# A change to a kernel

A Trainium2 kernel in raw Bass. Each change is traced through the code before it is run; then its result is given, and at the end why.

## The inputs

From the reference program:

~~~python
D_MODEL = 1024
BATCH = 1
SEQ = 256
DEPTH = 2
HEAD_DIM = 64
A_HEADS = 4
IDX_HEADS = 8
IDX_DIM = 64
DSA_TOPK_MAX = 256
DSA_IDX_SCALE = (IDX_HEADS ** -0.5) * (IDX_DIM ** -0.5)
B_HEADS = 4
MOBA_BLOCK = 256
MOBA_TOPK = 3
MOBA_Q_CHUNK = 64
C_HEADS = 8
Q_BLOCK = 128
D_FF = 2816
ROPE_THETA = 10000.0
RMS_EPS = 1e-6
A_WIDTH = A_HEADS * HEAD_DIM
B_WIDTH = B_HEADS * HEAD_DIM
C_WIDTH = C_HEADS * HEAD_DIM
MIX_WIDTH = A_WIDTH + B_WIDTH + C_WIDTH
IN_SIZES = (A_WIDTH, HEAD_DIM, HEAD_DIM, IDX_HEADS * IDX_DIM, IDX_DIM, IDX_HEADS,
            B_WIDTH, B_WIDTH, B_WIDTH,
            C_WIDTH, C_WIDTH, C_WIDTH, C_HEADS, C_WIDTH)
IN_WIDTH = sum(IN_SIZES)
POOL_WIDTH = 512
POOL_WINDOWS = (2, 4, 8, 16)
POOL_GROUPS = len(POOL_WINDOWS)
POOL_GROUP_DIM = POOL_WIDTH // POOL_GROUPS
GLA_HEADS = 4
GLA_DK = 64
GLA_DV = 128
GLA_KEY_WIDTH = GLA_HEADS * GLA_DK
GLA_VAL_WIDTH = GLA_HEADS * GLA_DV
GLA_GATE_RANK = 16
GLA_GATE_TAU = 16.0
GLA_CHUNK = 64
MLA_HEADS = 8
def setup_inputs(seed=0):
    out = dict(first_inputs(seed))
    for name, value in second_inputs(seed + 1).items():
        if name != "x":
            out[name + "_2"] = value
    return out
def setup_inputs(seed=0):
    import zlib
    import numpy as np
    out = dict(_drawn_inputs(seed))
    spreads = {}
    factors = {'a_q_norm': 3.562,
     'a_k_norm': 3.149,
     'b_q_norm': 3.802,
     'b_k_norm': 4.117,
     'c_q_norm': 3.568,
     'c_k_norm': 3.326,
     'norm_post_mix_2': 2.733,
     'norm_post_ffn_2': 3.663,
     'pool_scale_2': 3.296,
     'gla_norm_2': 5.078,
     'mla_q_norm_2': 8.0,
     'mla_kv_norm_2': 8.0}
    for name, (base, spread) in spreads.items():
        noise = np.random.default_rng([zlib.crc32(name.encode()), seed]).standard_normal(out[name].shape)
        drawn = base * np.exp(spread * noise) if base else spread * noise
        out[name] = __import__('jax').numpy.asarray(drawn.astype(out[name].dtype))
    for name, factor in factors.items():
        out[name] = (out[name] * factor).astype(out[name].dtype)
    return out
~~~

## The kernel

This version passes the check below. Parts that the changes do not touch are left out, as marked.

~~~python
from contextlib import ExitStack
import math
import numpy as np
import concourse.bass as bass
from concourse import mybir
F32 = mybir.dt.float32
F32R = mybir.dt.float32r
BF16 = mybir.dt.bfloat16
I32 = mybir.dt.int32
U32 = mybir.dt.uint32
ALU = mybir.AluOpType
ACT = mybir.ActivationFunctionType
AX_X = mybir.AxisListType.X
P = 128
SEQ, D, DEPTH = 256, 1024, 2
TT = SEQ // P
KC = D // P
F = 2816
STEPS = F // 256
EPS = 1e-6
NEG = -1e30
RING = 3
STATS_FFN, STATS_MIX = 6, 0
# ... lines 24 to 34 left out
def column_parts(widths):
    out, c0 = [], 0
    for n in widths:
        out += [(c0, n, k, kc) for k, kc in ([(0, 8)] if n <= 256 else [(0, 4), (4, 4)])]
# ... lines 39 to 42 left out
def groups_of(parts):
    cols = sorted({c for c, *_ in parts})
    return [(cols.index(c), k + kc == 8) for c, _, k, kc in parts]
# ... lines 46 to 92 left out
def ffn_parts(gate, gate0, up, up0, down, l):
    out = []
    for j in range(STEPS):
        out += [(gate, l, 0, KC, gate0 + 256 * j, 256), (up, l, 0, KC, up0 + 256 * j, 256)]
    for q in range(KC // 2):
        out += [(down, l, k * P, kc, 256 * q, 256) for k, kc in ((0, 8), (8, 8), (16, 6))]
    return out
def program_parts():
    parts, stages = [], []
    for l in range(DEPTH):
        for tag in ("f1", "mix", "f2"):
            stages.append((tag, l, len(parts)))
            if tag == "mix":
                parts += [("w_in", l, k * P, kc, c, n) for c, n, k, kc in WIN1]
                parts += [("w_out", l, k * P, kc, c, n) for c, n, k, kc in WOUT1]
# ... lines 108 to 110 left out
    for l in range(DEPTH):
        stages.append(("mix2", l, len(parts)))
        parts += [("w_in_2", l, k * P, kc, c, n) for c, n, k, kc in WIN2]
# ... lines 114 to 117 left out
        parts += [("w_o_2", l, k * P, kc, c, n) for c, n, k, kc in WO2]
# ... lines 119 to 121 left out
PARTS, STAGES = program_parts()
# ... lines 123 to 136 left out
def build(nc, w, out):
    with ExitStack() as ctx:
# ... lines 139 to 151 left out
        rows = sb("rows", [P, TT, D])
# ... lines 153 to 156 left out
        stat = sb("stat", [P, 212])
# ... lines 158 to 162 left out
        small1 = sb("small1", [P, DEPTH, SMALL1_W])
        small2 = sb("small2", [P, SMALL2_W])
        ps = ctx.enter_context(nc.psum_tensor("ps", [P, 8, 512], F32))
        g_tmp, u_tmp = ffn_tmp[:, 0:512], ffn_tmp[:, 512:1024]
        def cst(name):
            a, n = CONST_AT[name]
            return const[:, a:a + n]
        ident = cst("ident")
        ones_col = cst("ones")[:, 0:KC]
        ang = rows[:, 1, 0:32].rearrange("p (t n) -> p t n", t=TT)
        turns = rows[:, 1, 32:64].rearrange("p (t n) -> p t n", t=TT)
        rope2_ang = rows[:, 1, 64:128].rearrange("p (x t n) -> p x t n", x=2, t=TT)
        def sem(name):
            return ctx.enter_context(nc.semaphore(name))
        raw_in = [sem(f"raw_in{i}") for i in range(RING)]
        high_ready, low_ready, part_used = sem("high_ready"), sem("low_ready"), sem("part_used")
        const_in, tables_in, gains_in, setup_done = sem("const_in"), sem("tables_in"), sem("gains_in"), sem("setup_done")
        x_in = [sem(f"x_in{i}") for i in range(2)]
        small1_in, small2_in, pos_in = sem("small1_in"), sem("small2_in"), sem("pos_in")
# ... lines 182 to 188 stand in the diff
        out_ready, out_done = sem("out_ready"), sem("out_done")
        pT_before = [0, 1, 3, 4, 6, 7, 9, 10, 12]
        S = {n: sem(n) for n in (
            "post_mean", "post_root", "turn_done", "thi_ready", "tlo_ready", "rows_ready", "gmean", "groot",
            "proj_ready", "normed", "rope_ready", "cqk_ready", "qkT_done", "qkT_ready",
            "idx_done", "relu_ready", "idx_used", "mask_ready", "absz_ready", "ln_ready", "logf_ready",
            "cum_done", "aug_ready", "scores_done", "max_ready", "exp_ready", "pT_done", "pT_ready", "o_done",
            "o_ready", "poolT_done", "poolT_ready", "poolY_done", "poolY_ready", "a1T_done", "a1T_ready",
            "gz_done", "cums_done", "exps_ready", "decayed_ready", "gT_done", "gT_ready", "att_done", "att_ready",
            "kv_done", "state_ready", "go_done", "go_ready", "gla_done", "gla_ready", "branch_used", "branch_hi", "branch_lo",
            "up_ready", "kfull_ready", "qT_ready", "kT_ready", "gsq_ready", "pT2_ready", "gate_ready", "gated")}
        mixer_sems = list(S.values())
        block = ctx.enter_context(nc.Block())
        def n_of(i):
            return PARTS[i][3] * PARTS[i][5]
        def view(buf, i):
            _, _, _, kc, _, n = PARTS[i]
            return buf[:, i % RING, 0:kc * n].rearrange("p (k n) -> p k n", k=kc)
# ... lines 207 to 213 left out
        def split_lo(dve, i):
            if i >= NP_:
                return
            dve.wait_ge(high_ready, i + 1)
            s, n = i % RING, n_of(i)
            nc.vector.tensor_tensor(w_lo[:, s, 0:n], raw[:, s, 0:n], w_hi[:, s, 0:n].bitcast(F32),
                                    ALU.subtract).then_inc(low_ready, 1)
        def wait_chunk(engine, s, c):
# ... lines 222 to 227 left out
            elif tag == "mix2":
# ... lines 229 to 232 left out
            elif c % 2:
                engine.wait_ge(part_used, i0 + 2 * STEPS + 3 * (c // 2) + 3)
# ... lines 235 to 246 left out
        def region(a, shape):
# ... lines 248 to 251 left out
            elif len(shape) == 3:
# ... lines 253 to 269 left out
        proj2 = region(0, (TT, 2736))
        gates = region(5472, (TT, 3 * D))
        merged = rows
        pyT, gyT = region(11616, (4, SEQ)), region(12640, (4, SEQ))
        attm = region(13664, (2, 4, P))
        gla_o = region(14688, (TT, 512))
        pdT, q_dec, k_inv = region(15712, (4, SEQ)), region(15712, (TT, 256)), region(16224, (TT, 256))
        k_end = region(16736, (TT, 256))
        la, la_t = region(17248, (TT, 256)), region(17760, (TT, 256))
        a1T = region(18272, (256,))
        decay = region(18528, (2, 4))
        e_up, e_down, e_end = ffn_tmp[:, 0:512], ffn_tmp[:, 512:1024], region(17760, (512,))
        q_decT, k_invT = (ffn_tmp[:, 512 * x:512 * x + 512].rearrange("p (a b) -> p a b", a=2) for x in range(2))
        state = region(12640, (2, 3, P))
        qf = proj2[:, :, 0:768]
        k_full = proj2[:, :, 768:1536]
        v2 = proj2[:, :, 1536:2048]
        mla_qT, mla_kT = region(15712, (8, SEQ)), region(11616, (8, SEQ))
        mla_o = ffn_tmp[:, 0:1024].rearrange("p (t n) -> p t n", t=TT)
# ... lines 289 to 295 stand in the diff
        w_idx = stat[:, 192:208].rearrange("p (t n) -> p t n", t=TT)
        def head_gain(l):
            return small1[:, l, 0:384].rearrange("p (a b) -> p a b", a=6)
        def neg_max(b):
            return stat[:, 144 + 8 * (b % 4):148 + 8 * (b % 4)]
        def row_sum(b):
            return stat[:, 148 + 8 * (b % 4):152 + 8 * (b % 4)]
        def p_buf(b):
            return region(13664 + 1024 * (b % 2), (4, SEQ))
        def pT_buf(b, kt):
            return proj2[:, b % 2, 512 * kt:512 * kt + 512]
        def slot_of(i):
            return (i % 2) * 2 + i // 2
        def score_bank(b, i, n):
            return ps[:, 2 * (b % 2) + i % 2, (i // 2) * SEQ:(i // 2) * SEQ + n]
        def score_all(b, n):
            return ps[:, 2 * (b % 2):2 * (b % 2) + 2, :].rearrange("p b (c n) -> p b c n", c=2)[:, :, :, 0:n]
        def row_block(bl, t):
            if bl < 3:
# ... lines 315 to 351 left out
        QK_UNITS = [((12, 13), ("cqk_ready", 1), 0), ((14, 15), ("cqk_ready", 1), 1), ((3, 4), ("rope_ready", 1), 2),
# ... lines 353 to 378 left out
        def matmul_pair(bank, w_h, w_l, hl, start, stop):
            nc.tensor.matmul(ps[:, bank, :], w_h, hl.rearrange("p x n -> p (x n)"), start=start, stop=False, skip_group_check=True)
            return nc.tensor.matmul(ps[:, bank, 0:SEQ], w_l, hl[:, 0, :], start=False, stop=stop, skip_group_check=True)
        @block.tensor
        def _(pe):
            due = Due()
            def part_ready(i):
                pe.wait_ge(low_ready, i + 1)
            def stats_sum(bank):
                pe.wait_ge(acc_ready, due("acc_ready"))
                for t in range(TT):
                    m = nc.tensor.matmul(ps[:, bank, t:t + 1], acc[:, t * P:(t + 1) * P], ones_col[:, 0:1], start=True,
                                         stop=True, skip_group_check=True)
                m.then_inc(sum_done, 1)
            def to_rows(bank, col):
                for t in range(TT):
                    m = nc.tensor.matmul(ps[:, bank, SEQ + t * P:SEQ + (t + 1) * P], col[:, t:t + 1].to_broadcast([P, P]), ident,
                                         start=True, stop=True, skip_group_check=True)
                m.then_inc(bcast_done, 1)
            def ffn(i0, post_norm):
                x0 = due("xlo_ready", KC) - KC
                u0 = due("up_free", 2 * STEPS) - 2 * STEPS
                h0 = due("hidlo_ready", STEPS) - STEPS
                for p in range(2 * STEPS):
                    i = i0 + p
                    part_ready(i)
                    if p >= 3:
                        pe.wait_ge(up_free, u0 + p - 2)
# ... lines 407 to 422 stand in the diff
                for q in range(KC // 2):
                    if q == 1:
                        pe.wait_ge(up_free, u0 + 2 * STEPS)
                    for n, (k0, kc) in enumerate(((0, 8), (8, 8), (16, 6))):
                        i = i0 + 2 * STEPS + 3 * q + n
                        part_ready(i)
                        hi, lo = view(w_hi, i), view(w_lo, i)
                        for c in range(2):
                            for k in range(kc):
                                if q == 0 and c == 0 and (k0 + k) % 2 == 0:
                                    pe.wait_ge(hidlo_ready, h0 + (k0 + k) // 2 + 1)
                                m = matmul_pair(down_bank(2 * q + c), hi[:, k, c * P:(c + 1) * P], lo[:, k, c * P:(c + 1) * P],
                                                hid_hl[:, k0 + k, :, :], k0 + k == 0, k0 + k == FF - 1)
                            if n == 2 and c == 0:
                                m.then_inc(chunk_done, 1)
# ... lines 438 to 445 stand in the diff
                    pe.wait_ge(*ready[t])
                    for c in range(n):
                        m = nc.tensor.transpose(ps[:, bank + c // 2, (c % 2) * SEQ + t * P:(c % 2) * SEQ + (t + 1) * P],
                                                src[:, t, o + c * P:o + (c + 1) * P], ident)
                        if t == TT - 1 and (c % 2 == 1 or c == n - 1):
                            m.then_inc(S["turn_done"], 1)
            def whole_x(c):
                return x_hi(c), x_lo(c)
            def branch_x(c):
                return (b_hl[:, c, 0, :], b_hl[:, c, 1, :]) if c < 2 else (x_hi(3 + c), x_lo(3 + c))
            def project(i, banks, chunks, o=0, opens=True, closes=True, free=None, ready=None, x=whole_x, between=None):
                part_ready(i)
                if free is not None:
                    pe.wait_ge(*free)
                n_all = PARTS[i][5]
                hi, lo = view(w_hi, i), view(w_lo, i)
                for t in range(TT):
                    if t == 1 and between is not None:
                        between()
                    for c0 in range(0, n_all, 512):
                        n = min(512, n_all - c0)
                        for c in range(chunks):
                            if t == 0 and c0 == 0 and ready is not None and ready(o + c) is not None:
                                pe.wait_ge(*ready(o + c))
                            a_hi, a_lo = x(o + c)
                            m = matmul3(banks(t, c0, n), a_hi[:, t * P:(t + 1) * P], a_lo[:, t * P:(t + 1) * P], hi[:, c, c0:c0 + n], lo[:, c, c0:c0 + n],
                                        opens and c == 0, closes and c == chunks - 1)
                m.then_inc(part_used, 1)
            def pair_bank(m):
                return lambda t, c0, n: ps[:, 4 + 2 * (m % 2) + t, 0:n]
            def project_group(i0, parts, m, x0, between=None):
                (g, last), (_, _, c, kc) = groups_of(parts)[m], parts[m]
# ... lines 478 to 487 stand in the diff
                part_ready(i)
                hi, lo = view(w_hi, i), view(w_lo, i)
                last = m == 3 or parts is WO2 and m == 2
                for n in range(n_all // P):
                    c = c0 // P + n
                    if between is not None and n == n_all // 256:
                        between()
                    if n in held:
                        pe.wait_ge(*held[n])
                    if last and c >= 4:
                        pe.wait_ge(read[0], read[1] + c - 3)
                    for k in range(kc):
                        if n == 0 and ready is not None and k % 2 == 0:
                            pe.wait_ge(S["tlo_ready"], ready + k // 2 + 1)
                        hs = (hi[:, k, n * P:(n + 1) * P], lo[:, k, n * P:(n + 1) * P])
                        mk = m_hl[:, k0 + k, :, :]
                        nc.tensor.matmul(mixer_out(c), hs[0], mk[:, 0, :], start=m == 0 and k == 0, stop=False, skip_group_check=True)
                        nc.tensor.matmul(mixer_out(c), hs[0], mk[:, 1, :], start=False, stop=False, skip_group_check=True)
                        mm = nc.tensor.matmul(mixer_out(c), hs[1], mk[:, 0, :], start=False, stop=last and k == kc - 1, skip_group_check=True)
                    if last and n < n_all // P - 1:
# ... lines 508 to 547 left out
            def mixer1(s, i0):
# ... lines 549 to 551 left out
                x0 = due("xlo_ready", KC) - KC
                due("root_ready")
                def qk_turn(u):
                    blks, ready, bank = QK_UNITS[u]
                    pe.wait_ge(S[ready[0]], ready[1])
                    for x, bl in enumerate(blks):
                        for t in range(TT):
                            tr = nc.tensor.transpose(ps[:, bank, x * SEQ + t * P:x * SEQ + (t + 1) * P], row_block(bl, t), ident)
# ... lines 560 to 633 left out
                def after_part(m):
# ... lines 635 to 666 left out
                    if m == 14:
                        pe.wait_ge(S["proj_ready"], 7)
                        turn([(S["gated"], 1), (S["gated"], 2)], 4, mixed, o=4 * P, bank=4)
# ... lines 670 to 674 left out
                for m in range(len(WIN1)):
                    project_group(i0, WIN1, m, x0, lambda: within_part(m))
# ... lines 677 to 680 left out
                project_out(i0 + 15, WOUT1, 0, 0, held={0: (S["tlo_ready"], 2), 2: (S["proj_ready"], 8)}, between=turn_a1)
                scores(6)
                weigh(5)
                project_out(i0 + 15, WOUT1, 1, between=lambda: turn_p(6))
                turn([(S["o_ready"], 6)] * 2, 2, mixed, bank=3)
# ... lines 686 to 691 left out
                project_out(i0 + 15, WOUT1, 2, 2, between=turn_b1)
                weigh(7)
                turn([(S["o_ready"], 8)] * 2, 2, mixed, o=2 * P, bank=3)
                project_out(i0 + 15, WOUT1, 3, 3, read=(h_ready, H_BEFORE[s]))
            def mixer2(s, l, i0):
# ... lines 697 to 699 left out
                x0 = due("xlo_ready", KC) - KC
                due("root_ready")
# ... lines 702 to 793 left out
                for m in range(len(WIN2)):
                    project_group(i0, WIN2, m, x0)
# ... lines 796 to 800 left out
                for m in range(2):
                    project(k + m, pair_bank(m), 4, x=branch_x, ready=lambda c: None if c % 2 else (S["branch_lo"], c // 2 + 1), free=(S["proj_ready"], 11 + m))
                pe.wait_ge(S["tlo_ready"], 3)
                for m in range(2):
                    project(k + 2 + m, pair_bank(m), 3, free=(S["branch_used"], m + 1))
                project(k + 4, lambda t, c0, n: ps[:, 2 * t + c0 // 512, 0:n], 2, 3)
                pe.wait_ge(S["branch_lo"], 3)
                project(k + 5, pair_bank(0), 4, x=branch_x, free=(S["up_ready"], 2))
# ... lines 809 to 819 left out
                project(k + 6, pair_bank(1), 4, x=branch_x, free=(S["up_ready"], 4))
# ... lines 821 to 830 left out
                project(k + 7, pair_bank(0), 4, 4, ready=lambda c: None if c % 2 else (S["tlo_ready"], 4 + (c - 4) // 2))
                project(k + 8, pair_bank(1), 4, 4, between=turn_first)
                k += 9
                project_out(k, WO2, 0, 5, held={2: (S["branch_used"], 6)})
                turn([(S["branch_used"], 6)] * 2, 4, merged, o=4 * P, bank=2)
# ... lines 836 to 838 left out
                stats_sum(STATS_MIX)
                pe.wait_ge(root_ready, due("root_ready"))
                to_rows(STATS_MIX, post)
            pe.wait_ge(const_in, 16)
            pe.wait_ge(setup_done, 2)
            for s, (tag, l, i0) in enumerate(STAGES):
                if tag == "mix":
                    mixer1(s, i0)
                elif tag == "mix2":
# ... lines 848 to 851 left out
        def _(act):
            due = Due()
            def next_x(s, c, wait=True):
                if wait:
                    act.wait_ge(h_ready, due("h_ready"))
# ... lines 857 to 861 left out
            def turned_hi(mdue, n, gain, dst, o=0, bank=0):
                for c in range(n):
                    if c % 2 == 0:
                        act.wait_ge(S["turn_done"], mdue("turn_done"))
                    m = nc.scalar.activation(dst[:, o + c, 0, :], ps[:, bank + c // 2, (c % 2) * SEQ:(c % 2 + 1) * SEQ], ACT.Copy,
# ... lines 867 to 876 left out
            def ffn(s, i0, post_norm):
                due("root_ready")
                for p in range(2 * STEPS):
                    split_hi(act, i0 + p + 3)
                    if p % 2 == 0:
                        act.wait_ge(scaled_ready, due("scaled_ready"))
                        nc.scalar.activation(g_tmp, g_tmp, ACT.Silu).then_inc(silu_ready, 1)
                    else:
                        act.wait_ge(hid_ready, due("hid_ready"))
# ... lines 886 to 890 left out
                for q in range(KC // 2):
                    split_hi(act, i0 + 2 * STEPS + 3 * q + 3)
                    split_hi(act, i0 + 2 * STEPS + 3 * q + 4)
                    for c in (2 * q, 2 * q + 1):
                        if post_norm:
                            act.wait_ge(h_ready, due("h_ready"))
# ... lines 897 to 901 left out
                    if q < KC // 2 - 1:
                        split_hi(act, i0 + 2 * STEPS + 3 * q + 5)
                        if post_norm:
                            for c in (2 * q, 2 * q + 1):
                                post_gain(s, c, gained[:, c, :])
                if post_norm:
                    for c in (KC - 2, KC - 1):
                        post_gain(s, c, gained[:, c, :])
                    due("root_ready")
# ... lines 911 to 914 left out
                split_hi(act, i0 + 2 * STEPS + 14)
# ... lines 916 to 925 left out
            def evacuate(i0, parts, m, dst, kinds, dst2=None):
                (g, last), (c0, n, _, _) = groups_of(parts)[m], parts[m]
                if not last:
                    return
                act.wait_ge(part_used, i0 + m + 1)
                if g == 0:
                    act.wait_ge(root_ready, due("root_ready"))
                for a, b, func in kinds:
# ... lines 934 to 936 left out
                    for t in range(TT):
                        d = dst2[:, t, a - GATES:b - GATES] if dst2 is not None and a >= GATES else dst[:, t, a:b]
                        e = nc.scalar.activation(d, ps[:, 4 + 2 * (g % 2) + t, a - c0:b - c0], func, scale=rstd[:, t:t + 1])
                e.then_inc(S["proj_ready"], 1)
            def mixer1(s, l, i0):
# ... lines 942 to 950 left out
                def qk_copy(u):
                    blks, _, bank = QK_UNITS[u]
# ... lines 953 to 955 left out
                    if blks[0] >= 12:
                        x = blks[0] // 16
                        e = nc.scalar.activation(dst, ps[:, bank, 0:n], ACT.Copy, scale=c_gain[:, x:x + 1])
                    else:
                        e = nc.scalar.copy(dst, ps[:, bank, 0:n])
# ... lines 961 to 1003 left out
                def after_part(m):
                    last = groups_of(WIN1)[m][1]
# ... lines 1006 to 1034 left out
                    if m == 14:
                        turned_hi(mdue, 4, ones_col, m_hl, o=4, bank=4)
# ... lines 1037 to 1058 left out
                turned_hi(mdue, 2, ones_col, m_hl, bank=3)
# ... lines 1060 to 1062 left out
                turned_hi(mdue, 2, ones_col, m_hl, o=2, bank=3)
# ... lines 1064 to 1067 left out
            def mixer2(s, l, i0):
# ... lines 1069 to 1146 left out
                turned_hi(mdue, 4, ones_col, m_hl, o=4, bank=2)
# ... lines 1148 to 1155 left out
                due("root_ready")
# ... lines 1157 to 1176 left out
            for s, (tag, l, i0) in enumerate(STAGES):
                if tag == "mix":
                    mixer1(s, l, i0)
                elif tag == "mix2":
# ... lines 1181 to 1184 left out
        def _(dve):
            due = Due()
            chain = [0]
            def step(ins):
                chain[0] += 1
                ins.then_inc(dve_step, 1)
                dve.wait_ge(dve_step, chain[0])
            def inverse_root(mdue, dst, sums_, n):
                nc.vector.tensor_scalar(dst, sums_, 1 / n, EPS, ALU.mult, ALU.add).then_inc(S["gmean"], 1)
                dve.wait_ge(S["groot"], mdue("groot"))
            def next_x_lo(s, c):
                dve.wait_ge(xhi_ready, due("xhi_ready"))
                nc.vector.scalar_tensor_tensor(x_lo(c), h[:, c, :], gains[:, s, c:c + 1], x_hi(c).bitcast(F32), ALU.mult,
                                               ALU.subtract).then_inc(xlo_ready, 1)
            def add_square(c):
                dve.wait_ge(sq_ready, due("sq_ready"))
                if c == 0:
                    return
                m = nc.vector.tensor_tensor(acc, squares[:, 0, :] if c == 1 else acc, squares[:, c, :], ALU.add)
                if c == KC - 1:
                    m.then_inc(acc_ready, 1)
                else:
                    step(m)
# ... lines 1208 to 1230 stand in the diff
                    pair = gained[:, 2 * q:2 * q + 2, :]
                    for _ in range(2):
                        dve.wait_ge(gained_ready, due("gained_ready"))
                    step(nc.vector.tensor_tensor(pair, pair, row_b.unsqueeze(1).to_broadcast([P, 2, SEQ]), ALU.mult))
                    nc.vector.tensor_tensor(h[:, 2 * q:2 * q + 2, :], h[:, 2 * q:2 * q + 2, :], pair,
                                            ALU.add).then_inc(out_ready if last else h_ready, 1)
                    if q and not last:
                        next_x_lo(s + 1, 2 * q - 2)
                        next_x_lo(s + 1, 2 * q - 1)
                if not last:
                    next_x_lo(s + 1, KC - 2)
                    next_x_lo(s + 1, KC - 1)
                    for c in range(KC):
                        add_square(c)
            def turned_lo(mdue, n, gain, dst, o=0, bank=0):
                for c in range(n):
                    if c % 2 == 0:
                        dve.wait_ge(S["thi_ready"], mdue("thi_ready"))
                    m = nc.vector.scalar_tensor_tensor(dst[:, o + c, 1, :], ps[:, bank + c // 2, (c % 2) * SEQ:(c % 2 + 1) * SEQ],
# ... lines 1250 to 1252 left out
            def ffn(s, i0, post_norm_):
                def both(dst, p):
                    dve.wait_ge(part_used, i0 + p + 1)
                    b = pair_banks(p)
                    taken = STEPS * FFN_BEFORE[s] + p // 2
                    if taken and p % 2 == 0:
                        dve.wait_ge(hid_ready, taken)
                    elif taken:
                        dve.wait_ge(hidlo_ready, taken)
                    return nc.vector.tensor_reduce(dst.rearrange("p (f n) -> p f n", f=2), ps[:, b:b + 2, :].rearrange("p b (x n) -> p b n x", x=2),
                                                   AX_X, ALU.add).then_inc(up_free, 1)
                def scaled_gate(j):
                    dve.wait_ge(up_free, 2 * STEPS * FFN_BEFORE[s] + 2 * j + 1)
                    g2 = g_tmp.rearrange("p (f n) -> p f n", f=2)
                    nc.vector.tensor_tensor(g2, g2, row_b.unsqueeze(1).to_broadcast([P, 2, SEQ]), ALU.mult).then_inc(scaled_ready, 1)
                def hidden(j):
                    dve.wait_ge(up_free, 2 * STEPS * FFN_BEFORE[s] + 2 * j + 2)
                    dve.wait_ge(silu_ready, due("silu_ready"))
                    nc.vector.tensor_tensor(u_tmp, g_tmp, u_tmp, ALU.mult).then_inc(hid_ready, 1)
                def hidden_lo(j):
                    dve.wait_ge(hidhi_ready, due("hidhi_ready"))
                    nc.vector.tensor_tensor(hid_hl[:, 2 * j:2 * j + 2, 1, :], u_tmp.rearrange("p (f n) -> p f n", f=2),
                                            hid_hl[:, 2 * j:2 * j + 2, 0, :].bitcast(F32), ALU.subtract).then_inc(hidlo_ready, 1)
                both(g_tmp, 0)
                token_roots(STATS_FFN)
                due("root_ready")
                split_lo(dve, i0 + 3)
                both(u_tmp, 1)
                row_factor(STATS_FFN)
                scaled_gate(0)
                split_lo(dve, i0 + 4)
                hidden(0)
                for j in range(1, STEPS):
                    both(g_tmp, 2 * j)
                    hidden_lo(j - 1)
                    scaled_gate(j)
                    split_lo(dve, i0 + 2 * j + 3)
                    both(u_tmp, 2 * j + 1)
                    hidden(j)
                    split_lo(dve, i0 + 2 * j + 4)
                    if s == 0 and j == 1:
                        rope2_angles()
# ... lines 1295 to 1301 stand in the diff
                        wait_chunk(dve, s, c)
                        m = nc.vector.tensor_reduce(t, ps[:, b, :].rearrange("p (x n) -> p n x", x=2), AX_X, ALU.add)
                        if post_norm_:
                            m.then_inc(h_ready, 1)
                            if c >= 2:
                                add_square(c - 2)
                            continue
# ... lines 1309 to 1315 stand in the diff
                                add_square(c - 1)
                                add_square(c)
# ... lines 1318 to 1325 stand in the diff
            def attend(batches):
                nb = len(batches)
                for i in range(nb + 2):
                    if i < nb:
                        b = batches[i]
                        dve.wait_ge(S["scores_done"], i + 1)
                        mx = neg_max(i)
                        step(nc.vector.tensor_reduce(mx.rearrange("p (a b) -> p a b", a=2), score_all(i, b["nk"]), AX_X, ALU.max))
                        nc.vector.tensor_scalar(mx, mx, -b["scale"], None, ALU.mult).then_inc(S["max_ready"], 1)
                    if 1 <= i <= nb:
                        b = batches[i - 1]
                        for kt in range(b["qt"] + 1):
                            dve.wait_ge(S["pT_done"], pT_before[i - 1] + kt + 1)
                            nc.vector.tensor_copy(pT_buf(i - 1, kt), ps[:, 4 + kt, :]).then_inc(S["pT_ready"], 1)
                    if i >= 2:
                        b = batches[i - 2]
                        dve.wait_ge(S["o_done"], i - 1)
                        r_inv = row_sum(i - 2)
                        step(nc.vector.reciprocal(r_inv, r_inv))
# ... lines 1345 to 1348 left out
            def mixer1(s, l, i0):
# ... lines 1350 to 1353 left out
                token_roots(STATS_MIX)
                due("root_ready")
                def head_means(heads_):
                    n = 2 * heads_
                    dve.wait_ge(S["gsq_ready"], mdue("gsq_ready", 2))
                    step(nc.vector.tensor_reduce(group_ss[:, 0:n], ffn_tmp[:, 0:64 * n].rearrange("p (h n) -> p h n", n=64), AX_X, ALU.add))
                    nc.vector.tensor_scalar(group_rs[:, 0:n], group_ss[:, 0:n], 1 / 64, EPS, ALU.mult, ALU.add).then_inc(S["gmean"], 1)
# ... lines 1361 to 1373 left out
                def add_index(u):
# ... lines 1375 to 1377 left out
                    for x, hd in enumerate(hds):
                        base_ = negmask[:, SEQ - nk:SEQ] if (u % 4, x) == (0, 0) else score[:, qt, 0:nk]
                        ins = nc.vector.scalar_tensor_tensor(score[:, qt, 0:nk], relu_r[:, u % 2, x, 0:nk], w_idx[:, qt, hd:hd + 1],
                                                             base_, ALU.mult, ALU.add)
# ... lines 1382 to 1433 left out
                def after_part(m):
                    if m in (1, 7):
                        head_means(8)
                    if m == 5:
                        head_means(5)
                        nc.vector.tensor_scalar(w_idx, proj[:, :, I_W:I_W + 8], IDX_SCALE, None, ALU.mult)
                        for t in range(TT):
                            z = nc.vector.tensor_tensor(z_f[:, t, :], proj[:, t, C_F:C_F + 8], small1[:, l, 384:392], ALU.add)
# ... lines 1442 to 1447 left out
                    if m >= 10:
                        if m == 14:
                            turned_lo(mdue, 4, ones_col, m_hl, o=4, bank=4)
                        maxima(m - 9)
                        weighed(m - 10)
                    split_lo(dve, i0 + m + 3)
# ... lines 1454 to 1481 left out
                split_lo(dve, i0 + 18)
                turned_p(6)
                turned_lo(mdue, 2, ones_col, m_hl, bank=3)
                maxima(7)
                weighed(6)
                split_lo(dve, i0 + 19)
                turned_p(7)
                weighed(7)
                turned_lo(mdue, 2, ones_col, m_hl, o=2, bank=3)
                split_lo(dve, i0 + 20)
                due("sq_ready", KC)
                for c in range(KC):
                    wait_chunk(dve, s, c)
                    nc.vector.tensor_tensor(h[:, c, :], h[:, c, :], mixer_out(c), ALU.add).then_inc(h_ready, 1)
                    if c:
                        next_x_lo(s + 1, c - 1)
                next_x_lo(s + 1, KC - 1)
                split_lo(dve, i0 + 21)
            def mixer2(s, l, i0):
# ... lines 1501 to 1504 left out
                token_roots(STATS_MIX)
                due("root_ready")
                step(nc.vector.memset(attm, 0.0))
                def mla_norm():
                    sq = ffn_tmp[:, 0:1024].rearrange("p (t n) -> p t n", t=TT)
                    for c0, n, col in ((M_CQ, 384, 0), (M_CKV, 256, 2)):
                        x = proj2[:, :, c0:c0 + n]
                        step(nc.vector.tensor_tensor(sq[:, :, 0:n], x, x, ALU.mult))
                        step(nc.vector.tensor_reduce(group_ss[:, col:col + 2], sq[:, :, 0:n], AX_X, ALU.add))
# ... lines 1514 to 1518 left out
                def log_decay():
                    dve.wait_ge(S["gz_done"], 1)
                    for t in range(TT):
                        m = nc.vector.tensor_tensor(la[:, t, :], ps[:, 1, t * 256:(t + 1) * 256], b_gla, ALU.add)
# ... lines 1523 to 1533 left out
                def gla_mask_states():
# ... lines 1535 to 1540 left out
                    for n in range(3):
                        for pair in range(2):
# ... lines 1543 to 1545 left out
                            else:
                                m = nc.vector.scalar_tensor_tensor(state[:, pair, n, :], state[:, pair, n - 1, :],
                                                                   decay[:, pair, n:n + 1], kv, ALU.mult, ALU.add)
                            m.then_inc(S["state_ready"], 1)
                        dve.wait_ge(S["state_ready"], 2 * n + 2)
                def gla_norm_rows():
# ... lines 1552 to 1559 left out
                    step(nc.vector.tensor_reduce(group_ss[:, 0:8], ffn_tmp[:, 0:1024].rearrange("p (h n) -> p h n", n=P), AX_X, ALU.add))
# ... lines 1561 to 1570 left out
                for m in range(len(WIN2)):
                    split_lo(dve, i0 + m + 3)
# ... lines 1573 to 1575 left out
                def branch(m, g, i):
                    dve.wait_ge(part_used, i + 1)
                    y = ps[:, 4 + 2 * (m % 2):6 + 2 * (m % 2), :]
                    gate = gates[:, :, g * D + 512 * m:g * D + 512 * (m + 1)]
# ... lines 1580 to 1582 left out
                    else:
                        step(nc.vector.tensor_tensor(gate, gate, y, ALU.mult))
                        nc.vector.tensor_tensor(dst, dst, gate, ALU.add).then_inc(S["branch_used"], 1)
                rows_lo(2, x_hl[:, 5:7, 1, :], x_hl[:, 5:7, 0, :], pyT[:, 2:4, :]).then_inc(S["branch_lo"], 1)
                turned_lo(mdue, 5, mla_gain, x_hl)
                for m in range(2):
                    branch(m, 0, i0 + 23 + m)
                    split_lo(dve, i0 + 26 + m)
                rows_lo(3, b_hl[:, :, 1, :], b_hl[:, :, 0, :], gyT[:, 0:2, :])
                rows_lo(4, x_hl[:, 5:7, 1, :], x_hl[:, 5:7, 0, :], gyT[:, 2:4, :]).then_inc(S["branch_lo"], 1)
                for m in range(3):
                    split_lo(dve, i0 + 28 + m)
                for m in range(2):
                    branch(m, 1, i0 + 28 + m)
                    if m == 0:
                        split_lo(dve, i0 + 31)
                attend(batches2())
                turned_lo(mdue, 4, ones_col, x_hl, o=4)
                split_lo(dve, i0 + 32)
                branch(0, 2, i0 + 30)
                turned_lo(mdue, 4, ones_col, m_hl)
                branch(1, 2, i0 + 31)
                split_lo(dve, i0 + 33)
                split_lo(dve, i0 + 34)
# ... lines 1607 to 1614 stand in the diff
                step(nc.vector.tensor_copy(pos_f[:, :], pos_i[:, :]))
                for t in range(TT):
                    step(nc.vector.tensor_scalar(ang[:, t, :], cst("freq"), pos_f[:, t:t + 1], None, ALU.mult))
                two_pi = 2 * math.pi
                c1 = 6.28125
                c2 = round((two_pi - c1) * 2 ** 20) / 2 ** 20
                c3 = two_pi - c1 - c2
                for x, quarter in enumerate((0.0, 0.25)):
                    r = rope2_ang[:, x]
                    step(nc.vector.tensor_scalar(turns, ang[:, :, :], 1 / two_pi, quarter, ALU.mult, ALU.add))
                    step(nc.vector.tensor_scalar(turns, turns, 12582912.0, None, ALU.add))
                    step(nc.vector.tensor_scalar(turns, turns, -12582912.0, None, ALU.add))
                    step(nc.vector.scalar_tensor_tensor(r, turns, -c1, ang[:, :, :], ALU.mult, ALU.add))
                    step(nc.vector.scalar_tensor_tensor(r, turns, -c2, r, ALU.mult, ALU.add))
                    step(nc.vector.scalar_tensor_tensor(r, turns, -c3, r, ALU.mult, ALU.add))
                    step(nc.vector.tensor_scalar(r, r, math.pi / 2 * (x == 1), 3.1415925, ALU.add, ALU.min))
                    step(nc.vector.tensor_scalar(r, r, -3.1415925, None, ALU.max))
                nc.vector.memset(rope2_pad[:, :], 0.0).then_inc(ang_set, 1)
            dve.wait_ge(gains_in, 16)
            dve.wait_ge(const_in, 16)
            for half in range(2):
                dve.wait_ge(x_in[half], 16)
                for c in range(4 * half, 4 * half + 4):
                    next_x_lo(0, c)
            split_lo(dve, 0)
            split_lo(dve, 1)
            for c in range(KC):
                add_square(c)
            split_lo(dve, 2)
            for s, (tag, l, i0) in enumerate(STAGES):
                if tag == "mix":
                    mixer1(s, l, i0)
                elif tag == "mix2":
# ... lines 1648 to 1651 left out
        def _(pool):
            due = Due()
            chain = [0]
            def step(ins):
                chain[0] += 1
                ins.then_inc(pool_step, 1)
                pool.wait_ge(pool_step, chain[0])
            def rotate(src, heads_, half, cos, sin, dst, ta, tb):
# ... lines 1660 to 1667 left out
                step(nc.gpsimd.tensor_tensor(dst[:, :, 1, :], a[:, :, 1, :], b[:, :, 0, :], ALU.add))
            def token_roots(v):
                pool.wait_ge(mean_ready, due("mean_ready"))
                nc.gpsimd.tensor_tensor(v, v, cst("minus_half").to_broadcast([P, v.shape[1]]), ALU.pow).then_inc(root_ready, 1)
# ... lines 1672 to 1679 left out
            for s, (tag, l, i0) in enumerate(STAGES):
                token_roots(rstd)
                if s and STAGES[s - 1][0] in ("mix", "mix2"):
                    pool.wait_ge(hidlo_ready, STEPS * FFN_BEFORE[s] + 3)
# ... lines 1684 to 1686 left out
                if tag == "mix":
# ... lines 1688 to 1708 left out
                    for c in range(KC):
                        pool.wait_ge(sq_ready, SQUARES[s] + c + 1)
                        if c:
                            m = nc.gpsimd.tensor_tensor(acc, squares[:, 0, :] if c == 1 else acc, squares[:, c, :], ALU.add)
# ... lines 1713 to 1734 left out
                if tag in ("mix2", "ff2"):
                    token_roots(post)
def lay_out(inputs):
# ... lines 1738 to 1742 left out
    for i, (name, l, r0, kc, c0, n) in enumerate(PARTS):
        t = a[name][l, r0:r0 + kc * P, c0:c0 + n]
        parts[i, :, 0:kc * n] = t.reshape(kc, P, n).transpose(1, 0, 2).reshape(P, kc * n)
# ... lines 1746 to 1762 left out
def kernel(**inputs):
# ... lines 1764 to 1774 left out
    return np.ascontiguousarray(r.results[0]["out_h"].transpose(1, 0, 2).reshape(D, SEQ).T)[None]
~~~

## The check

Each version is built for the chip and then run in the instruction-level simulator with its race detector on. The run must end, and the outputs must be finite and agree with the reference within bounds. A version can fail by a data race, a semaphore race, a deadlock, NaN or inf, wrong values, a read of memory that it has not written, or a refusal by the build. The simulator fills memory that was never written with NaN and refuses most reads of bytes that still belong to an earlier tile.

## Change 1, to the kernel above

~~~diff
--- before.py
+++ after.py
@@ -182,7 +182,7 @@
         ang_set, sin_set, dve_step, pool_step = sem("ang_set"), sem("sin_set"), sem("dve_step"), sem("pool_step")
         chunk_done, h_ready, xhi_ready, xlo_ready = sem("chunk_done"), sem("h_ready"), sem("xhi_ready"), sem("xlo_ready")
         sq_ready, acc_ready, sum_done, mean_ready = sem("sq_ready"), sem("acc_ready"), sem("sum_done"), sem("mean_ready")
-        root_ready, factor_ready, bcast_done = sem("root_ready"), sem("factor_ready"), sem("bcast_done")
+        root_ready, bcast_done = sem("root_ready"), sem("bcast_done")
         gained_ready, sets_clear = sem("gained_ready"), sem("sets_clear")
         up_free, scaled_ready, silu_ready, hid_ready = sem("up_free"), sem("scaled_ready"), sem("silu_ready"), sem("hid_ready")
         hidhi_ready, hidlo_ready = sem("hidhi_ready"), sem("hidlo_ready")
@@ -289,7 +289,7 @@
         rope_c, rope_d = region(17760, (256,)), region(18016, (256,))
         b_gla, w_a2, w_pool = small2[:, 0:256], small2[0:16, 256:512], small2[:, 512:1024]
         pool_scale, gla_gain, mla_gain = small2[:, 1024:1028], small2[:, 1028:1032], small2[:, 1032:1037]
-        sums, rstd_sq, rstd, post = stat[:, 0:2], stat[:, 2:4], stat[:, 4:6], stat[:, 6:8]
+        eps_ms, rstd, post = stat[:, 2:4], stat[:, 4:6], stat[:, 6:8]
         group_ss, group_rs = stat[:, 8:44], stat[:, 44:80]
         z_f, z_abs, z_ln = (stat[:, 80 + 16 * i:96 + 16 * i].rearrange("p (t n) -> p t n", t=TT) for i in range(3))
         top8 = stat[:, 184:192]
@@ -407,16 +407,15 @@
                     hi, lo = view(w_hi, i), view(w_lo, i)
                     order = [(c, f) for f in range(2) for c in range(KC)]
                     if p == 0:
-                        pe.wait_ge(xlo_ready, x0 + 6)
                         order = [(c, f) for c in range(KC) for f in range(2)]
                     for c, f in order:
-                        if p == 0 and c >= 6 and f == 0:
+                        if p == 1 and (c, f) == (0, 1):
+                            stats_sum(STATS_FFN)
+                        if p == 0 and f == 0:
                             pe.wait_ge(xlo_ready, x0 + c + 1)
                         m = matmul_pair(pair_banks(p) + f, hi[:, c, f * P:(f + 1) * P], lo[:, c, f * P:(f + 1) * P],
                                         x_hl[:, c, :, :], c == 0, c == KC - 1)
                     m.then_inc(part_used, 1)
-                    if p == 0:
-                        stats_sum(STATS_FFN)
                     if p == 1:
                         pe.wait_ge(root_ready, due("root_ready"))
                         to_rows(STATS_FFN, rstd)
@@ -438,8 +437,7 @@
                         m.then_inc(part_used, 1)
                 if post_norm:
                     stats_sum(STATS_FFN)
-                    due("root_ready")
-                    pe.wait_ge(factor_ready, due("factor_ready"))
+                    pe.wait_ge(root_ready, due("root_ready"))
                     to_rows(STATS_FFN, post)
             def turn(ready, n, src, o=0, bank=0):
                 for t in range(TT):
@@ -478,10 +476,8 @@
                 free = (S["proj_ready"], g - 1) if g >= 2 and c == 0 else None
                 ready = None
                 if g == 0:
-                    ready = lambda k: (xlo_ready, x0 + max(6, k + 1))
-                project(i0 + m, pair_bank(g), kc, c, c == 0, last, free, ready, between=between)
-                if m == 0:
-                    stats_sum(STATS_MIX)
+                    ready = lambda k: (xlo_ready, x0 + k + 1)
+                project(i0 + m, pair_bank(g), kc, c, c == 0, last, free, ready, between=(lambda: stats_sum(STATS_MIX)) if m == 1 else between)
             def project_out(i0, parts, m, ready=None, read=None, held={}, between=None):
                 i = i0 + m
                 c0, n_all, k0, kc = parts[m]
@@ -1208,23 +1204,20 @@
             def token_roots(bank):
                 dve.wait_ge(sum_done, due("sum_done"))
                 nc.vector.tensor_scalar(rstd, ps[:, bank, 0:TT], 1 / D, EPS, ALU.mult, ALU.add).then_inc(mean_ready, 1)
+                step(nc.vector.tensor_scalar(eps_ms, ps[:, bank, 0:TT], EPS / D, EPS * EPS, ALU.mult, ALU.add))
             def row_factor(bank):
                 dve.wait_ge(bcast_done, due("bcast_done"))
                 step(nc.vector.tensor_copy(row_b, ps[:, bank, SEQ:2 * SEQ]))
-            def post_norm(s, bank, scaled, added=0):
+            def post_norm(s, bank, scaled, part, added=0):
                 for c in range(added, KC):
                     add_square(c)
-                if scaled:
-                    step(nc.vector.tensor_tensor(rstd_sq, rstd, rstd, ALU.mult))
                 dve.wait_ge(sum_done, due("sum_done"))
                 if scaled:
-                    step(nc.vector.tensor_tensor(sums, ps[:, bank, 0:TT], rstd_sq, ALU.mult))
-                    nc.vector.tensor_scalar(post, sums, 1 / D, EPS, ALU.mult, ALU.add).then_inc(mean_ready, 1)
-                    dve.wait_ge(root_ready, due("root_ready"))
-                    nc.vector.tensor_tensor(post, post, rstd, ALU.mult).then_inc(factor_ready, 1)
+                    nc.vector.scalar_tensor_tensor(post, ps[:, bank, 0:TT], 1 / D, eps_ms, ALU.mult, ALU.add).then_inc(mean_ready, 1)
                 else:
                     nc.vector.tensor_scalar(post, ps[:, bank, 0:TT], 1 / D, EPS, ALU.mult, ALU.add).then_inc(mean_ready, 1)
-                    due("root_ready")
+                due("root_ready")
+                split_lo(dve, part)
                 row_factor(bank)
                 last = s + 1 == len(STAGES)
                 for q in range(KC // 2):
@@ -1295,7 +1288,8 @@
                 hidden_lo(STEPS - 1)
                 for q in range(KC // 2):
                     split_lo(dve, i0 + 2 * STEPS + 3 * q + 3)
-                    split_lo(dve, i0 + 2 * STEPS + 3 * q + 4)
+                    if q < KC // 2 - 1:
+                        split_lo(dve, i0 + 2 * STEPS + 3 * q + 4)
                     for c in (2 * q, 2 * q + 1):
                         b = down_bank(c)
                         t = gained[:, c, :]
@@ -1309,7 +1303,9 @@
                         step(m)
                         step(nc.vector.scalar_tensor_tensor(t, t, 0.5, row_b, ALU.mult, ALU.mult))
                         nc.vector.tensor_tensor(h[:, c, :], h[:, c, :], t, ALU.add).then_inc(h_ready, 1)
-                        if c % 2:
+                        if c >= KC - 2:
+                            next_x_lo(s + 1, c)
+                        elif c % 2:
                             next_x_lo(s + 1, c - 1)
                             next_x_lo(s + 1, c)
                             if c < KC - 1:
@@ -1318,8 +1314,9 @@
                     if q < KC // 2 - 1:
                         split_lo(dve, i0 + 2 * STEPS + 3 * q + 5)
                 if post_norm_:
-                    post_norm(s, STATS_FFN, True, KC - 2)
+                    post_norm(s, STATS_FFN, True, i0 + 2 * STEPS + 13, KC - 2)
                 else:
+                    split_lo(dve, i0 + 2 * STEPS + 13)
                     add_square(KC - 2)
                     add_square(KC - 1)
                 split_lo(dve, i0 + 2 * STEPS + 14)
@@ -1607,8 +1604,7 @@
                 turned_lo(mdue, 4, ones_col, m_hl, o=4, bank=2)
                 split_lo(dve, i0 + 35)
                 split_lo(dve, i0 + 36)
-                post_norm(s, STATS_MIX, False)
-                split_lo(dve, i0 + 37)
+                post_norm(s, STATS_MIX, False, i0 + 37)
                 split_lo(dve, i0 + 38)
             def rope2_angles():
                 dve.wait_ge(pos_in, 16)
~~~

### Trace

1. Hunks in order.
 - Semaphore `factor_ready` goes.
 - `sums, rstd_sq` go; `eps_ms = stat[:, 2:4]` comes.
 - FFN: the `x0 + 6` wait becomes one wait per chunk, and `stats_sum(STATS_FFN)` (bank 6) moves from after p=0 into p=1, before (0, 1).
 - FFN end: PE waits `root_ready`, not `factor_ready`.
 - `project_group`: wait `x0 + k + 1`; `stats_sum(STATS_MIX)` (bank 0) moves to `between` of m=1.
 - DVE `token_roots` gains an `eps_ms` read of `ps[:, bank, 0:TT]`; `post_norm` uses it, drops its `root_ready` wait and takes a `split_lo(dve, part)`.
 - FFN tail: `split_lo` of +13 moves, and chunks 6 and 7 get their own `next_x_lo`.
 - mix2: `split_lo(i0 + 37)` moves into `post_norm`.

2. Is the algebra kept? Before: `post` = (sum·rstd²/D + EPS)^-0.5 · rstd = (sum/D + EPS/rstd²)^-0.5. With 1/rstd² = ms/D + EPS, the added term is ms·EPS/D + EPS², which is exactly `EPS / D, EPS * EPS`. Pool's `ALU.pow` with minus_half then gives the final value. Values agree.

3. Are the operands legal and written? The `scalar_tensor_tensor` has one PSUM tensor (bank) and one SBUF tensor (`eps_ms`), within the one-PSUM-input limit. `eps_ms` is written in `token_roots` of the same stage under `step`, so DVE waits for completion before any later read. Only a left-out use of the removed names could object; no printed line has one.

4. Does the count of `root_ready` still match? PE formerly took `due` and waited on `factor_ready`; now it waits on the same `due`. DVE keeps one bookkeeping `due` in both arms. Pool's `token_roots(post)` is unchanged. The counts agree.

5. Can PE write banks too early now that `xlo_ready >= x0 + 6` is gone? After an FFN without post norm, the next stage's first matmul also needs `part_ready(i0')`, and i0' = i0+34. Its `split_lo` is `i0 + 2 * STEPS + 3 * q + 3` with q=3, issued after DVE reduced chunks 0 to 5 (each followed by a `step`). So chunks 0 to 5 are still read first, the same guarantee as xlo 6.

6. After mixer1 that cover is absent, since parts 19 and 20 are split before the `h` loop. xlo 1 means only `mixer_out(0)` and `(1)` are read. `held={0: (tlo_ready,2), 2: (proj_ready,8)}` and the c-3 wait point to banks 4 to 7 for `mixer_out`. `pair_banks` is left out; `p >= 3` with `p - 2` shows three pairs, and pair 0 apart from banks 4 to 7 would be safe. By p=2, xlo 8 has been met, so all reads are over. No printed line shows a clash.

7. Does moving `stats_sum` deadlock? It now sits behind `part_ready(i0' + 1)`. FFN without post norm: `split_lo(... + 13)` is i0+35 = i0'+1, issued before the last two `add_square`s and before the next `token_roots`. With post norm and in mix2 it is issued inside `post_norm`, before `row_factor`. After mixer1, part 20 is split before the loop. At start, parts 0 and 1 precede the squares. The ACT side of part i0+37 in mix2 is left out. In mix stages m=1 drops `within_part(1)`, whose body is left out; group 0 is not finished before part 1, so it has little to do. No cycle is found.

8. Do `next_x_lo(6)` and `(7)` stall? At c=6 `h_ready` has been incremented before DVE waits `xhi_ready`, and `next_x` on ACT waits one `h_ready` per chunk. Order is kept.

9. Now the added `eps_ms` read. The lines are: `nc.vector.tensor_scalar(rstd, ps[:, bank, 0:TT], ...).then_inc(mean_ready, 1)`, then `step(nc.vector.tensor_scalar(eps_ms, ps[:, bank, 0:TT], ...))`. The first instruction alone releases Pool: `pool.wait_ge(mean_ready, ...)`, pow, `root_ready`. At p=1 PE does `pe.wait_ge(root_ready, ...)` and `to_rows(STATS_FFN, rstd)`, which writes `ps[:, 6, 256:512]`. Does anything hold that write behind the second DVE read of `ps[:, 6, 0:2]`?

10. Candidates for stage s, FFN: p=0 and p=1 need low_ready i0+2, raised before `token_roots`. The next DVE increments after `eps_ms` are `split_lo(dve, i0 + 3)` (low_ready i0+4) and `up_free` from `both(u_tmp, 1)`. PE first asks for part i0+3 and `up_free` at p=3, after `to_rows`. `step` increments `dve_step`, on which only DVE waits. Pool's `root_ready` depends on the first instruction only. So no chain runs from `eps_ms` to `to_rows`.

11. Do the disjoint columns save it? The Trainium skill's PSUM page says a TensorE write and a VectorE read in one bank × quadrant collide even at disjoint columns, and that the guard must be by bank. Both touch bank 6 on all 128 partitions. The surrounding code keeps that rule: the `c - 3` wait in `project_out`, `thi_ready` taken per pair of chunks. Before the change the only read of the mean came before `mean_ready`, hence before `to_rows`.

12. The mix case: bank 0's `eps_ms` read is followed by `split_lo` calls, so any PE write after part i0+3 is ordered; within WIN1 the `qk_turn` comes later. That place closes; the FFN one does not.

13. Weighing: arithmetic, counts, part order and chunk order hold. The open point is the unordered DVE read of bank 6 against PE's `to_rows` write, present in each FFN stage. In time the read likely ends before Pool's pow, so a checker that looks only at actual overlap might stay silent; one that asks for an order by bank reports it. The forecast is a data race in the form of a PSUM bank conflict.

Verdict before the run: it fails with a data race (chance of passing: 40 in 100).

### Result

The version failed with a data race.

~~~text
PsumBankConflict: PSUM bank conflict (core 0): PE WRITE(ps) and the earlier DVE READ(ps) both use PSUM bank 6, partitions 0-31, and nothing orders them: the earlier instruction is DVE instruction #21 and engine PE is only synchronized with DVE instructions through #20.
Prior Instruction I-14341 : DVE TensorScalarPtr out=[dt.float32@stat_set+2:[[212, 128], [1, 2]]] in=[dt.float32@ps_set+3072:[[4096, 128], [1, 2]], 0.0000000009765625, 0.000000000001] op0=AluOpType.mult reverse0=False op1=AluOpType.add reverse1=False apply_transpose=False is_tensor_scalar_addr=False is_scalar_tensor_tensor=False is_tensor_tensor_scan=False negate_second_output=False  update:S[dve_step]++1
Current Instruction I-775 :  PE Matmult wait:S[root_ready]>=1 out=[dt.float32@ps_set+3328:[[4096, 128], [1, 128]]] in=[dt.float32@const_set:[[2725, 128], [1, 128]], dt.float32@stat_set+4:[[212, 128], [0, 128]]] start_tensor_calc=True stop_tensor_calc=True tile_size=(128, 128) tile_position=(0, 0) 
~~~

## Trying a fix

Steps 9 to 11 found this fault: DVE #21 is the `eps_ms` read of bank 6, `mean_ready` rides on #20, and PE's `to_rows` write follows only `root_ready`. A repair must put both reads before that increment; swapping them in `token_roots` mends both banks.

~~~diff
--- before.py
+++ after.py
@@ -1204,6 +1204,6 @@
             def token_roots(bank):
                 dve.wait_ge(sum_done, due("sum_done"))
+                step(nc.vector.tensor_scalar(eps_ms, ps[:, bank, 0:TT], EPS / D, EPS * EPS, ALU.mult, ALU.add))
                 nc.vector.tensor_scalar(rstd, ps[:, bank, 0:TT], 1 / D, EPS, ALU.mult, ALU.add).then_inc(mean_ready, 1)
-                step(nc.vector.tensor_scalar(eps_ms, ps[:, bank, 0:TT], EPS / D, EPS * EPS, ALU.mult, ALU.add))
             def row_factor(bank):
                 dve.wait_ge(bcast_done, due("bcast_done"))
~~~

`step` makes DVE wait for the `eps_ms` read before it issues the `rstd` instruction, whose completion raises `mean_ready`. Pool's `root_ready`, and so `to_rows`, then follows both reads. No count and no operand changes, and `eps_ms` is still complete before `post_norm`. What remains is a second fault that this one hid: the relaxed `xlo_ready` waits against left-out bank maps, or the order of ACT's split of part i0+37 in mix2. Neither shows in printed lines, so a pass is likely. Chance of passing: 87 in 100.

The patched version passed the check.

The run confirms that the order was the fault and that neither place the forecast doubted fails the check; the patched version was not run on a chip. It is a cure that gives up only the overlap of the `eps_ms` read with Pool's pow. "follows only `root_ready`": PE also waits for `low_ready` and `acc_ready`, both raised before these reads. "mends both banks": by step 12, which rests on left-out lines, bank 0 had nothing to mend. "must put both reads before that increment" is too strict: a further wait of PE, for a count that the `eps_ms` read raises, would also order the write.

## Why change 1 failed

By the Trainium skill's PSUM page, two engines must be ordered by bank and quadrant, not by column. Before the change `token_roots` held one read of the mean, and that read raised `mean_ready` itself.

On a chip the order is equally missing; overlapping accesses raise an error and can return wrong data. Whether they overlap in time is not run; the Pool pow between makes it unlikely.

The trace in hindsight. The forecast was right, and steps 9 to 11 decided it. The offsets, counted in fp32 elements, agree: 3072 is 6 × 512 and 3328 is 256 columns further. The patched version settles the doubts of steps 3, 6 and 7, since it differs from the failing one only in the order of the two reads. Step 6 rested on the left-out `pair_banks` and `mixer_out`, step 7 on the left-out ACT side and the body of `within_part`, and step 12 on left-out lines of the mix stages; those guesses were not needed. Step 13's doubt that the checker might need actual overlap is settled: it reported missing order.

To carry over. When a second read of a PSUM bank is added beside one whose completion releases another engine, check that the other engine's later write to the same bank and quadrants is ordered after every such read, for instance by an increment on the last one, even where the write touches other columns.
